# A change to a kernel

A Trainium2 kernel in Tile. Each change is traced through the code before it is run; then its result is given, and at the end why.

## The inputs

From the reference program:

~~~python
D_MODEL = 1024
BATCH = 1
SEQ = 512
DEPTH = 2
DEC_BATCH = 1
DEC_SEQ = 64
PAST_LEN = 256
CHUNK = 64
N_META = 16
D_RNN = D_MODEL
N_RNN_BLOCKS = 8
RNN_BLOCK = D_RNN // N_RNN_BLOCKS
CONV_W = 4
LRU_C = 8.0
N_HEADS = 8
HEAD_DIM = D_MODEL // (2 * N_HEADS)
V_DIM = 2 * HEAD_DIM
QK_W = N_HEADS * 2 * HEAD_DIM
D_ATT = N_HEADS * V_DIM
IN_COLS = 2 * D_RNN + 2 * QK_W + 2 * D_ATT + 2 * D_MODEL
Q_BLOCK = 128
ROPE_THETA = 10000.0
EPS = 1e-6
kernel_name = "hawk_diffattn_gated_stream_step"
F32 = jnp.float32
_drawn_inputs = setup_inputs
def setup_inputs(seed: int = 0) -> dict:
    key = jax.random.key(seed)
    ks = jax.random.split(key, 32)
    def nrm(k, shape, scale):
        return jax.random.normal(k, shape, F32) * scale
    u = jax.random.uniform(ks[12], (DEPTH, D_RNN), F32, 0.9, 0.999)
    return {
        "x_prompt": nrm(ks[0], (BATCH, SEQ, D_MODEL), 1.0),
        "x_sample": nrm(ks[1], (DEC_BATCH, DEC_SEQ, D_MODEL), 1.0),
        "cache_k": nrm(ks[2], (DEPTH, DEC_BATCH, PAST_LEN, N_HEADS, 2, HEAD_DIM), 1.0),
        "cache_v": nrm(ks[3], (DEPTH, DEC_BATCH, PAST_LEN, N_HEADS, V_DIM), 1.0),
        "state_conv": nrm(ks[4], (DEPTH, DEC_BATCH, CONV_W - 1, D_RNN), 1.0),
        "state_rnn": nrm(ks[5], (DEPTH, DEC_BATCH, D_RNN), 0.5),
        "meta_tokens": nrm(ks[6], (N_META, D_MODEL), 1.0),
        "norm_w": 1.0 + nrm(ks[7], (DEPTH, D_MODEL), 0.01),
        "w_in": nrm(ks[8], (DEPTH, D_MODEL, IN_COLS), D_MODEL ** -0.5),
        "conv_w": nrm(ks[9], (DEPTH, CONV_W, D_RNN), CONV_W ** -0.5),
        "conv_b": nrm(ks[10], (DEPTH, D_RNN), 0.01),
        "w_rg": nrm(ks[11], (DEPTH, N_RNN_BLOCKS, RNN_BLOCK, RNN_BLOCK), RNN_BLOCK ** -0.5),
        "b_rg": nrm(ks[13], (DEPTH, D_RNN), 0.01),
        "w_ig": nrm(ks[14], (DEPTH, N_RNN_BLOCKS, RNN_BLOCK, RNN_BLOCK), RNN_BLOCK ** -0.5),
        "b_ig": nrm(ks[15], (DEPTH, D_RNN), 0.01),
        "lru_lambda": jnp.log(u) - jnp.log1p(-u),
        "lambda_q1": nrm(ks[16], (DEPTH, HEAD_DIM), 0.1),
        "lambda_k1": nrm(ks[17], (DEPTH, HEAD_DIM), 0.1),
        "lambda_q2": nrm(ks[18], (DEPTH, HEAD_DIM), 0.1),
        "lambda_k2": nrm(ks[19], (DEPTH, HEAD_DIM), 0.1),
        "subln_w": 1.0 + nrm(ks[20], (DEPTH, V_DIM), 0.01),
        "w_proj_rnn": nrm(ks[21], (DEPTH, D_RNN, D_MODEL), D_RNN ** -0.5),
        "w_proj_att": nrm(ks[22], (DEPTH, D_ATT, D_MODEL), D_ATT ** -0.5),
        "w_out": nrm(ks[23], (DEPTH, D_MODEL, D_MODEL), D_MODEL ** -0.5),
        "final_norm_w": 1.0 + nrm(ks[24], (D_MODEL,), 0.01),
    }
def setup_inputs(seed=0):
    import zlib
    import numpy as np
    out = dict(_drawn_inputs(seed))
    spreads = {}
    factors = {'norm_w': 4.846,
     'b_rg': 8.0,
     'b_ig': 8.0,
     'lambda_q2': 2.682,
     'lambda_k2': 8.0,
     'subln_w': 8.0,
     'final_norm_w': 32.409,
     'cache_k': 8.0,
     'cache_v': 8.0,
     'conv_b': 4.622}
    for name, (base, spread) in spreads.items():
        noise = np.random.default_rng([zlib.crc32(name.encode()), seed]).standard_normal(out[name].shape)
        drawn = base * np.exp(spread * noise) if base else spread * noise
        out[name] = __import__('jax').numpy.asarray(drawn.astype(out[name].dtype))
    for name, factor in factors.items():
        out[name] = (out[name] * factor).astype(out[name].dtype)
    return out
~~~

## The kernel

This version passes the check below. Parts that the changes do not touch are left out, as marked.

~~~python
import math
from contextlib import ExitStack
import numpy as np
import concourse.bass as bass
import concourse.tile as tile
from concourse import mybir
from concourse._compat import with_exitstack
import concourse._compat as _compat
def _warn_once_fixed(msg, *args, **kwargs):
    kwargs.pop("level", None)
    pass
_compat.warn_once_per_call_stack = _warn_once_fixed
_compat.log.warn_once_per_call_stack = _warn_once_fixed
try:
    import concourse.bass as _b
    _b.log.warn_once_per_call_stack = _warn_once_fixed
except Exception:
    pass
FT = mybir.dt.float32
FR = mybir.dt.float32r
BF = mybir.dt.bfloat16
I32 = mybir.dt.int32
AF = mybir.ActivationFunctionType
OP = mybir.AluOpType
AX = mybir.AxisListType
D = 1024
DEPTH = 2
NS, NM, NF = 64, 16, 512
T = NS + NM + NF
PAST = 256
NH = 8
KT = 8
EPS = 1e-6
XR, ZR, QO, KO, VO, ZA, GR, GA = [i * 1024 for i in range(8)]
TW = 596
ARENA = 51
MASKED = -3.0e38
def f32(ap):
    return ap.bitcast(FT)
def type_segments(l, c0, n):
    bounds = ((0, 64, "S"), (64, 80, "M"), (80, T, "F")) if l == 0 else ((0, 16, "M"), (16, 80, "S"), (80, T, "F"))
    out = []
    for a, b, t in bounds:
        lo, hi = max(a, c0), min(b, c0 + n)
        if lo < hi:
            out.append((lo, hi - lo, t, lo - a))
    return out
CANON = {"S": 0, "M": 64, "F": 80}
def canon_segments(l, c0, n):
    if l == 0:
        return [(c0, n, c0)]
    return [(a, m, CANON[t] + i) for a, m, t, i in type_segments(l, c0, n)]
@with_exitstack
def tile_kernel(ctx, tc, I, O):
    nc = tc.nc
    V, S, P, PE, SY = nc.vector, nc.scalar, nc.gpsimd, nc.tensor, nc.sync
    ctx.enter_context(tc.manual_schedule())
    def pool(name, **kw):
        return tc.tile_pool(name=name, bufs=1, reuse_waits="tile", **kw)
    cn = ctx.enter_context(pool("cn"))
    wp = ctx.enter_context(pool("wp"))
    sm = ctx.enter_context(pool("sm"))
    ar = ctx.enter_context(pool("ar"))
    dr = ctx.enter_context(tc.tile_pool(name="dr", bufs=1, space=bass.MemoryType.DRAM))
    ps = ctx.enter_context(pool("ps", space=bass.MemoryType.PSUM))
    def blk(name, dt=FT, w=T):
        return ar.tile([128, w], dt, name=name, tag="blk", bufs=ARENA)
    def ps_d():
        return ps.tile([128, 512], FT, name="pd", bufs=2)
    def ps_t():
        return ps.tile([128, 512], FT, name="pt", bufs=3)
    def ps_s():
        return ps.tile([128, 2, 512], FT, name="pss")
    def ps_o():
        return ps.tile([128, 512], FT, name="po")
    def small(name, n, dt=FT, bufs=2):
        return sm.tile([128, n], dt, name=name, bufs=bufs)
    seq, index = [], {}
    def add(key, *loads):
        index[key] = len(seq)
        seq.append(loads)
    def col(w, c):
        return w[:, c:c + 128].rearrange("(k p) c -> p k c", p=128)
    def order_rnn():
        return ("ga0 ga1 ga2 ga3 ga4 ga5 ga6 xr0 zr0 ga7 xr1 zr1 xr2 zr2 xr3 zr3 pa0 pa1 xr4 zr4 xr5 zr5 pa2 "
                "xr6 zr6 xr7 zr7 pa3 pa4 pa5 pa6 pa7").split()
    for l in range(DEPTH):
        win = I["w_in"][l]
        for h in range(NH):
            add((l, f"A{h}"), col(win, QO + 128 * h), col(win, KO + 128 * h))
            add((l, f"B{h}"))
            add((l, f"V{h}"), col(win, VO + 128 * h))
            add((l, f"Z{h}"), col(win, ZA + 128 * h))
        for nm in order_rnn():
            c = 128 * int(nm[2:])
            add((l, nm), col(I["w_proj_att"][l], c) if nm[:2] == "pa" else col(win, {"ga": GA, "xr": XR, "zr": ZR}[nm[:2]] + c))
        for j in range(KT):
            add((l, f"gr{j}"), col(win, GR + 128 * j))
# ... lines 99 to 104 left out
    stg, wt = {}, {}
    def wdma(n):
        if n < len(seq):
            stg[n] = []
            for src in seq[n]:
                t = wp.tile([128, KT, 128], FT, name="stg", bufs=4)
                SY.dma_start(t, src)
                stg[n].append(t)
    def wparts(piece):
        n, q = divmod(piece, 2)
# ... lines 115 to 125 left out
    def whi(piece):
        n, q = divmod(piece, 2)
        if n < len(seq):
            if q == 0:
                wt[n] = [wp.tile([128, KT, 128], FR, name=x, bufs=3) for x in ("wh", "wl")]
            for src, hi, lo in wparts(piece):
                S.activation(hi, src, AF.Copy)
    def wlo(piece, E=V):
        if piece < 2 * len(seq):
            for src, hi, lo in wparts(piece):
                E.tensor_tensor(lo, src, f32(hi), op=OP.subtract)
    deferred = []
    def later(f):
        deferred.append(f)
    def flush():
        fs = deferred[:]
        deferred.clear()
        for f in fs:
            f()
    active = []
    def step():
        for g in list(active):
            try:
                next(g)
            except StopIteration:
                active.remove(g)
    upto = {}
    def ahead(f, last):
        for i in range(upto[f], last + 1):
            f(i)
        upto[f] = max(upto[f], last + 1)
    def dense(key, xs, evac, cols, hook=None, banks=(ps_d, ps_d)):
        n = index[key]
        single = len(cols) == 1
        ahead(wdma, n + 3 + single)
        wh, wl = wt[n]
        xh, xl = xs
        for hf, (c0, m) in enumerate(cols):
            p = banks[hf]()
            i = 0
            for k in range(KT):
                for a, b in ((wh, xh), (wh, xl), (wl, xh)):
                    PE.matmul(p[:, :m], a[:, k], b[k][:, c0:c0 + m], start=(i == 0), stop=(i == 23))
                    i += 1
            flush()
            if hook:
                hook(hf)
            evac(hf, c0, m, p)
            step()
            if single:
                ahead(whi, 2 * n + 5)
            ahead(wlo, 2 * n + (5 if single else hf + 3))
            ahead(whi, 2 * n + (6 if single else hf + 4))
        del wt[n]
    ALL = [(0, 296), (296, 296)]
    def live(l):
        return ALL if l == 0 else [(16, 288), (304, 288)]
    ident = cn.tile([128, 128], FT, name="ident")
    S.dma_start(ident, I["ident"])
    prm_in = blk("prm_in", w=256).rearrange("p (a b) -> p a b", a=2)
    def prow(c, r0, src, n, q=SY):
        q.dma_start(prm_in[r0:r0 + n, c, :], src)
    prow(0, 0, I["norm_w"].rearrange("l (j p) -> (l j) p", p=128), 16, S)
    xt = [[blk("xt", w=512) for _ in range(2)] for _ in range(5)]
    for g in range(2):
        gc = slice(512 * g, 512 * g + 512)
        for t in range(4):
            SY.dma_start(xt[t][g], I["x_prompt"][0, 128 * t:128 * (t + 1), gc])
        SY.dma_start(xt[4][g][:NS], I["x_sample"][0][:, gc])
        SY.dma_start(xt[4][g][NS:NS + NM], I["meta_tokens"][:, gc])
        if g == 0:
            wdma(0)
    wdma(1)
    wdma(2)
    rc = cn.tile([128, T], FT, name="rc")
    rs = cn.tile([128, T], FT, name="rs")
    rb = cn.tile([128, T], FT, name="rb")
    def load_rope(l, q):
        for k, t in enumerate((rc, rs)):
            for c, n, src in canon_segments(l, 0, T):
                q.dma_start(t[:, c:c + n], I["rope"][k][:, src:src + n])
    load_rope(0, SY)
    msk_in = blk("msk_in", w=416)
    SY.dma_start(msk_in[:2], I["msk"])
    lamin = blk("lamin", w=512).rearrange("p (a l d) -> p a l d", a=4, l=DEPTH)
    for i, nm in enumerate(("lambda_q1", "lambda_k1", "lambda_q2", "lambda_k2")):
        a = I[nm]
        SY.dma_start(lamin[:, i], bass.AP(tensor=a.tensor, offset=a.offset, ap=[[0, 128], [64, DEPTH], [1, 64]]))
    prow(0, 16, I["conv_w"].rearrange("l k (j p) -> (l k j) p", p=128), 64)
    prow(0, 80, I["conv_b"].rearrange("l (j p) -> (l j) p", p=128), 16)
# ... lines 216 to 222 left out
    ones = cn.tile([128, 128], FT, name="ones")
    V.memset(ones, 1.0)
    MAGIC = 0x5F3759DF
    def rsqrt(x, n, E=V):
        y = small("ny", 8)[:, :n]
        a = small("na", 8)[:, :n]
        b = small("nb", 8)[:, :n]
        E.tensor_scalar(y.bitcast(I32), x.bitcast(I32), -0.5, float(MAGIC), op0=OP.mult, op1=OP.add)
        E.tensor_scalar(b, x, -0.5, None, op0=OP.mult)
        for _ in range(3):
            E.tensor_tensor(a, y, y, op=OP.mult)
            E.tensor_tensor(a, a, b, op=OP.mult)
            if E is V:
                E.scalar_tensor_tensor(y, a, 1.5, y, op0=OP.add, op1=OP.mult)
            else:
                E.tensor_scalar(a, a, 1.5, None, op0=OP.add)
                E.tensor_tensor(y, y, a, op=OP.mult)
        return y
    TILES = [(80 + 128 * i, 128) for i in range(4)] + [(0, 80)]
    def rstd(ss, n=5, E=V):
        v = small("v5", 5)[:, :n]
        E.tensor_scalar(v, ss, 1.0 / D, EPS, op0=OP.mult, op1=OP.add)
        return rsqrt(v, n, E)
# ... lines 246 to 261 left out
    def set_rb(y, E=V):
        for t, (c, n) in enumerate(TILES):
            dg = sm.tile([128, 128], FT, name="dg", bufs=3)
            E.tensor_scalar(dg[:n, :n], ident[:n, :n], y[:n, t:t + 1], None, op0=OP.mult)
            p = ps_t()
            PE.matmul(p[:, :n], ones[:n, :], dg[:n, :n], start=True, stop=True)
            S.activation(rb[:, c:c + n], p[:, :n], AF.Copy)
        V.tensor_tensor(rc, rc, rb, op=OP.mult)
        V.tensor_tensor(rs, rs, rb, op=OP.mult)
    hsp = [dr.tile([KT, 128, T], FT, name=f"hsp{l}") for l in range(DEPTH)]
    prm = cn.tile([128, 2, 128], FT, name="prm")
    nw = cn.tile([128, 16], FT, name="nw")
    hb = cn.tile([128, 32], FT, name="hb")
    spc = cn.tile([128, 2, 16], FT, name="spc")
    lm = cn.tile([128, 8], FT, name="lm")
    msk = cn.tile([2, 416], BF, name="msk")
    def norm_w(l, j): return nw[:, 8 * l + j:8 * l + j + 1]
    def conv_w(l, k, j): return prm[:, 0, 16 + 32 * l + 8 * k + j:16 + 32 * l + 8 * k + j + 1]
    def conv_b(l, j): return prm[:, 0, 80 + 8 * l + j:80 + 8 * l + j + 1]
    def state_rnn(l, j): return prm[:, 1, 16 + 8 * l + j:16 + 8 * l + j + 1]
    def state_conv(l, k, j): return prm[:, 1, 32 + 24 * l + 8 * k + j:32 + 24 * l + 8 * k + j + 1]
    def half_brg(l, j): return hb[:, 8 * l + j:8 * l + j + 1]
    def half_big(l, j): return hb[:, 16 + 8 * l + j:16 + 8 * l + j + 1]
    def sp_m4(l, j): return spc[:, 0, 8 * l + j:8 * l + j + 1]
    def sp_p2(l, j): return spc[:, 1, 8 * l + j:8 * l + j + 1]
    def neg_lam(l): return lm[:, 4 + l:5 + l]
    def sub_w(l): return lm[:, 6 + l:7 + l]
    lam_init = [0.8 - 0.6 * math.exp(-0.3 * l) for l in range(DEPTH)]
    def parameter_steps():
# ... lines 291 to 330 left out
        V.tensor_scalar(hb, prm[:, 0, 96:128], 0.5, None, op0=OP.mult)
    def split(x, c0=0, name="s"):
        hi, lo = blk(name + "h", FR), blk(name + "l", FR)
        S.activation(hi[:, c0:], x[:, c0:], AF.Copy)
        later(lambda: V.tensor_tensor(lo[:, c0:], x[:, c0:], f32(hi[:, c0:]), op=OP.subtract))
        return hi, lo
# ... lines 337 to 339 left out
    ss0 = cn.tile([128, 2, 5], FT, name="ss0")
# ... lines 341 to 347 left out
    def products(k, n):
        for u, hf, p in units:
            if u == n:
                c0, m = ALL[hf]
                for i, (a, b) in enumerate(((0, hwh), (0, hwl), (1, hwh))):
                    PE.matmul(p[:, :m], wt[n][a][:, k], b[k][:, c0:c0 + m], start=(k == 0 and i == 0),
                              stop=(k == KT - 1 and i == 2))
    def squares(g):
        for t, (c, n) in enumerate(TILES):
            if t < 3:
                S.activation(junk[0][:n], xt[t][g][:n], AF.Square, accum_out=ss0[:n, g, t:t + 1])
            else:
                V.scalar_tensor_tensor(junk[1][:n], xt[t][g][:n], 1.0, xt[t][g][:n], op0=OP.mult, op1=OP.mult,
                                       accum_out=ss0[:n, g, t:t + 1])
    def rows_to_channels(k):
        g, kk = divmod(k, 4)
        ks = slice(128 * kk, 128 * kk + 128)
        pa = ps_t()
# ... lines 366 to 381 left out
        V.scalar_tensor_tensor(hwl[k], hc, norm_w(0, k), f32(hwh[k]), op0=OP.mult, op1=OP.subtract)
# ... lines 383 to 386 left out
    whi(0)
    wlo(0)
    whi(1)
    wlo(1)
    rows_to_channels(2)
    rows_to_channels(3)
    whi(2)
    whi(3)
    wlo(2, P)
    wlo(3, P)
    for k in range(4):
        products(k, 0)
# ... lines 399 to 410 left out
    whi(5)
    wlo(4)
    wlo(5)
    products(4, 0)
    products(5, 0)
    products(6, 0)
    products(7, 0)
    set_rb(y0, P)
    for k in range(4, KT):
        products(k, 1)
    del wt[0], wt[1]
    wdma(4)
    upto.update({wdma: 5, wlo: 6, whi: 6})
    def head_steps(l, h, at, AM, QF, KF, ck, cv, vT, zg, oa):
        nq_s = 80 if l == 0 else 64
        kc = at.tile([128, PAST], FT, name="kc")
        V.transpose(kc, ck.rearrange("p b j -> p (b j)"))
        yield
        ks = [at.tile([128, PAST + T], FR, name=f"ks{c}") for c in range(2)]
        qs = [blk(f"qs{c}", FR) for c in range(2)]
        ql = blk("ql", FR)
        a, b = slice(0, 64), slice(64, 128)
        def build(c):
            own, oth = (a, b) if c == 0 else (b, a)
            S.activation(ks[c][own, :PAST], kc[own], AF.Copy)
            S.activation(ks[c][own, PAST:], KF[own, :T], AF.Copy)
            S.activation(qs[c][own], QF[own], AF.Copy)
            S.activation(qs[c][oth], QF[own], AF.Copy)
            def lows():
                V.tensor_tensor(ks[c][oth, :PAST], kc[own], f32(ks[c][own, :PAST]), op=OP.subtract)
                V.tensor_tensor(ks[c][oth, PAST:], KF[own, :T], f32(ks[c][own, PAST:]), op=OP.subtract)
                V.tensor_tensor(ql[own], QF[own], f32(qs[c][own]), op=OP.subtract)
            later(lows)
        Z = at.tile([128, 2, 5], FT, name="Z", bufs=2)
        ss = at.tile([128, 5], FT, name="ss", bufs=2)
        P.memset(Z, 1.0)
        P.memset(ss, 1.0)
        AT, PT, pcs = {}, {}, {}
        def scores(p, slot, c, q0, nq, k0, n, mask):
            hi = a if c == 0 else b
            nn = max(n, 256)
            PE.matmul(p[:nq, slot, :nn], qs[c][:, q0:q0 + nq], ks[c][:, k0:k0 + nn], start=True, stop=False)
            if mask == "S":
                PE.matmul(p[:nq, slot, :n], msk[:, :80], msk[:, 80:80 + n], start=False, stop=False)
            PE.matmul(p[:nq, slot, :nn], ql[hi, q0:q0 + nq], ks[c][hi, k0:k0 + nn], start=False, stop=True)
        def combine(i, nq, n):
            rz = at.tile([128, 1], FT, name="rz", bufs=2)
            V.reciprocal(rz[:nq], Z[:nq, 1, i:i + 1])
            V.scalar_tensor_tensor(rz[:nq], rz[:nq], neg_lam(l)[:nq], Z[:nq, 0, i:i + 1], op0=OP.mult, op1=OP.mult)
            AT[i] = blk("AT")
            p0, p1 = pcs[i, 0], pcs[i, 1]
            m = NM if i < 4 else 0
            if m:
                V.scalar_tensor_tensor(AM[:, i, :m], p1[:, :m], rz, p0[:, :m], op0=OP.mult, op1=OP.add)
            V.scalar_tensor_tensor(AT[i][:nq, m:n], p1[:nq, m:n], rz[:nq], p0[:nq, m:n], op0=OP.mult, op1=OP.add)
        def S_step(i, c=None):
            if i < 4:
                q0, nq, k0, n, mask = 80 + 128 * i, 128, PAST + 64, 16 + 128 * (i + 1), "F"
            else:
                q0, nq, k0 = 0, nq_s, 0
                n, mask = (336, "S") if l == 0 else (320, None)
            p = ps_s()
            nm = at.tile([128, 2], FT, name="nm", bufs=2)
            if c is None:
                for cc in range(2):
                    scores(p, cc, cc, q0, nq, k0, n, mask)
                if mask == "F":
                    V.memset(p[:64, :, n - 64:n], MASKED)
                V.tensor_reduce(nm[:nq], p[:nq, :, :n], axis=AX.X, op=OP.max, negate=True)
                for cc in range(2):
                    pcs[i, cc] = blk("P")
                    S.activation(pcs[i, cc][:nq, :n], p[:nq, cc, :n], AF.Exp, bias=nm[:nq, cc:cc + 1],
                                 accum_out=Z[:nq, cc, i:i + 1])
                later(lambda: combine(i, nq, n))
            else:
                scores(p, 0, c, q0, nq, k0, 264, None)
                scores(p, 1, c, q0, nq, k0 + 264, 264, None)
                V.memset(p[:64, 1, 200:264], MASKED)
                V.tensor_reduce(nm[:, :1], p[:, :, :264], axis=AX.XY, op=OP.max, negate=True)
                pcs[i, c] = blk("P")
                S.activation(pcs[i, c][:, :528].rearrange("p (a b) -> p a b", a=2), p[:, :, :264], AF.Exp,
                             bias=nm[:, :1], accum_out=Z[:, c, i:i + 1])
                if c == 1:
                    later(lambda: combine(i, 128, 528))
        def T_step(i):
            t = PT[i] = at.tile([128, i + 1 if i < 4 else 3, 128], FT, name=f"PT{i}")
            A = AT[i]
            pa = ps_t()
            if i < 4:
                for j in range(i + 1):
                    PE.transpose(pa[:, 128 * j:128 * (j + 1)], A[:, 16 + 128 * j:144 + 128 * j], ident)
                S.activation(t.rearrange("p a b -> p (a b)"), pa[:, :128 * (i + 1)], AF.Copy)
            else:
                nq = nq_s
                for j in range(2):
                    PE.transpose(pa[:, 128 * j:128 * j + nq], A[:nq, 128 * j:128 * (j + 1)], ident[:nq, :nq])
                PE.transpose(pa[:nq, 256:256 + nq], A[:nq, 256:256 + nq], ident[:nq, :nq])
                pv = pa.rearrange("p (a b) -> p a b", b=128)
                S.activation(t[:, 0:2, :nq], pv[:, 0:2, :nq], AF.Copy)
                V.tensor_copy(t[:nq, 2, :nq], pv[:nq, 2, :nq])
        def PV_step(i, p):
            t, nq = PT[i], 128 if i < 4 else nq_s
            if i < 4:
                o, r = p[:, :128], slice(32 * i, 32 * i + NM)
                PE.matmul(o, PM[r], vm[r], start=True, stop=False)
                for j in range(i + 1):
                    PE.matmul(o, t[:, j], vt[:, j], start=False, stop=(j == i))
            else:
                for j in range(2):
                    PE.matmul(p[:nq, :128], t[:, j, :nq], cv[:, j], start=(j == 0), stop=False)
                PE.matmul(p[:nq, :128], t[:nq, 2, :nq], vt[:nq, 4], start=False, stop=True)
            S.activation(oraw[:nq, i], p[:nq, :128], AF.Copy)
            sq = at.tile([128, 128], FT, name="sq")
            S.activation(sq[:nq], oraw[:nq, i], AF.Square, accum_out=ss[:nq, i:i + 1])
        build(0)
        yield
        build(1)
        yield
        S_step(3, 0)
        yield
        S_step(3, 1)
        kv = at.tile([128, 38, 32], FT, name="kv")
        kvd = dr.tile([2, 608, 128], FT, name=f"kv{l}{h}")
        V.transpose(kv[:, 19:].rearrange("p a b -> p (a b)"), vT)
        yield
        S_step(2)
        V.transpose(kv[:, :19].rearrange("p a b -> p (a b)"), KF)
        yield
        for g in range(4):
            r = slice(32 * g, 32 * g + 32)
            SY.dma_start(kvd.rearrange("x (b i) c -> i (x b) c", i=32)[:, :, r], kv[r])
        S_step(1)
        T_step(3)
        yield
        vt = at.tile([128, 5, 128], FT, name="vt")
        vm = at.tile([128, 128], FT, name="vm")
        SY.dma_start(vt[:, 0:4], kvd[1, 80:T].rearrange("(j p) e -> p j e", p=128))
        SY.dma_start(vt[:80, 4], kvd[1, :80])
        for i in range(4):
            SY.dma_start(vm[32 * i:32 * i + NM], kvd[1, 64:80])
        S_step(0)
        T_step(2)
        yield
        S_step(4)
        T_step(1)
        yield
        for x, nm in enumerate("kv"):
            for a, n, br in ((64, NM + NF, "prompt"), (0, NS, "sample")):
                dst = O[f"new_{nm}_{br}"][l, 0, :, h]
                if x == 0:
                    dst = dst.rearrange("t c d -> t (c d)")
                SY.dma_start(dst, kvd[x, a:a + n])
        T_step(0)
        PM = at.tile([128, 128], FT, name="PM")
        pm = ps_t()
        PE.transpose(pm[:, :128], AM.rearrange("p a b -> p (a b)"), ident)
        S.activation(PM, pm[:, :128], AF.Copy)
        yield
        T_step(4)
        oraw = at.tile([128, 5, 128], FT, name="oraw")
        P.memset(oraw[64:, 4], 0.0)
        PV_step(3, ps_o())
        PV_step(2, ps_t())
        yield
        PV_step(1, ps_o())
        PV_step(0, ps_t())
        yield
        PV_step(4, ps_t())
        rz0 = at.tile([128, 5], FT, name="rz0", bufs=2)
        V.reciprocal(rz0, Z[:, 0])
        yield
        v = at.tile([128, 5], FT, name="vv", bufs=2)
        P.tensor_tensor(v, ss, rz0, op=OP.mult)
        P.tensor_tensor(v, v, rz0, op=OP.mult)
        P.tensor_scalar(v, v, 1.0 / 128, EPS, op0=OP.mult, op1=OP.add)
        y = rsqrt(v, 5, P)
        P.tensor_tensor(y, y, rz0, op=OP.mult)
        yield
        yield
        on = oraw
        P.tensor_tensor(on[:, 0:4], oraw[:, 0:4], y[:, 0:4].unsqueeze(2).to_broadcast([128, 4, 128]), op=OP.mult)
        P.tensor_scalar(on[:nq_s, 4], oraw[:nq_s, 4], y[:nq_s, 4:5], None, op0=OP.mult)
        yield
        ob = at.tile([128, 20, 32], FT, name="ob")
        V.transpose(ob.rearrange("p a b -> p (a b)"), on.rearrange("p a b -> p (a b)"))
        yield
        od = dr.tile([32, 20, 4, 32], FT, name=f"od{l}{h}")
        for g in range(4):
            SY.dma_start(od[:, :, g], ob[32 * g:32 * g + 32])
        yield
        o = oa[h] = blk("oa")
        c0 = 0 if l == 0 else 16
        ov = od.rearrange("r (i a) q t -> r i a (q t)", a=4)
        for g in range(4):
            SY.dma_start(o[32 * g:32 * g + 32, 80:].rearrange("r (i t) -> r i t", t=128), ov[:, :4, g])
        SY.dma_start(o[:, c0:80], ov[:, 4, :, :nq_s].rearrange("r a t -> a r t"))
        yield
        yield
        V.scalar_tensor_tensor(o[:, c0:], o[:, c0:], sub_w(l), zg[:, c0:], op0=OP.mult, op1=OP.mult)
    def head(l, h, at, AM, hw, oa, hook, after):
        ck = at.tile([128, 8, 32], FT, name="ck", bufs=2)
        kin = I["cache_k"][l, 0, :, h].rearrange("(b i) c d -> i b (c d)", i=32)
        for g in range(4):
            SY.dma_start(ck[32 * g:32 * g + 32], kin[:, :, 32 * g:32 * g + 32])
        cv = at.tile([128, 2, 128], FT, name="cv", bufs=3)
        SY.dma_start(cv, I["cache_v"][l, 0, :, h, :].rearrange("(t p) e -> p t e", p=128))
        QF, KF, vT, zt, zg = [None] * 5
        t1, t2, t3, t4 = [None] * 4
        def evac_a(hf, c0, m, p):
            nonlocal t1, t4
            if hf == 0:
                t1, t4 = blk("t1"), blk("t4")
            for a, n, cc in canon_segments(l, c0, m):
                V.tensor_tensor(t1[:, cc:cc + n], p[:, a - c0:a - c0 + n], rc[:, a:a + n], op=OP.mult)
                V.tensor_tensor(t4[:, cc:cc + n], p[:, a - c0:a - c0 + n], rs[:, a:a + n], op=OP.mult)
        def evac_b(hf, c0, m, p):
            nonlocal t2, t3, QF, KF
            if hf == 0:
                t2, t3, QF, KF = blk("t2"), blk("t3"), blk("QF"), blk("KF", w=608)
                P.memset(KF[:, T:], 0.0)
            for a, n, cc in canon_segments(l, c0, m):
                V.tensor_tensor(t2[:, cc:cc + n], p[:, a - c0:a - c0 + n], rs[:, a:a + n], op=OP.mult)
                V.tensor_tensor(t3[:, cc:cc + n], p[:, a - c0:a - c0 + n], rc[:, a:a + n], op=OP.mult)
            cs = slice(c0, c0 + m)
            for g in range(4):
                dst, r0 = (QF, KF)[g // 2], 64 * (g % 2)
                rows = slice(32 * g, 32 * g + 32)
                P.tensor_tensor(dst[r0:r0 + 32, cs], t1[rows, cs], t2[rows, cs], op=OP.subtract)
                P.tensor_tensor(dst[r0 + 32:r0 + 64, cs], t3[rows, cs], t4[rows, cs], op=OP.add)
        def evac_v(hf, c0, m, p):
            nonlocal vT
            if hf == 0:
                vT = blk("vT", w=608)
                P.memset(vT[:, T:], 0.0)
            for a, n, cc in canon_segments(l, c0, m):
                V.tensor_tensor(vT[:, cc:cc + n], p[:, a - c0:a - c0 + n], rb[:, a:a + n], op=OP.mult)
        def evac_z(hf, c0, m, p):
            nonlocal zt, zg
            if hf == 0:
                zt, zg = blk("zt"), blk("zg")
            silu(zt, zg, c0, m, p)
        if l == 0 and h == 0:
            def evac_ab(hf):
                if hf == 0:
                    ahead(whi, 7)
                    ahead(wlo, 6)
                    active.append(parameter_steps())
                for i, (c0, m) in enumerate(ALL):
                    (evac_a, evac_b)[hf](i, c0, m, units[2 * hf + i][2])
            dense((l, f"V{h}"), hw, evac_v, ALL, evac_ab, (ps_o, ps_t))
            for k in range(KT):
                SY.dma_start(hsp[0][k], hcs[k])
            hcs.clear()
        elif hook:
            held = []
            def hold(hf, c0, m, p):
                held.append((hf, c0, m, p))
            def evac_ab(hf, c0, m, p):
                hold(hf, c0, m, p)
                if hf == 0:
                    after()
                    for x in held[:2]:
                        evac_a(*x)
                else:
                    for x in held[2:]:
                        evac_b(*x)
            dense((l, f"A{h}"), hw, hold, ALL, hook)
            two = ps_s()
            dense((l, f"B{h}"), hw, evac_ab, ALL, None, (lambda: two[:, 0], lambda: two[:, 1]))
            dense((l, f"V{h}"), hw, evac_v, ALL)
        else:
            dense((l, f"A{h}"), hw, evac_a, ALL)
            dense((l, f"B{h}"), hw, evac_b, ALL)
            dense((l, f"V{h}"), hw, evac_v, ALL)
        dense((l, f"Z{h}"), hw, evac_z, live(l))
        active.append(head_steps(l, h, at, AM, QF, KF, ck, cv, vT, zg, oa))
    def silu(zt, zg, c0, m, p):
        cs = slice(c0, c0 + m)
        V.tensor_tensor(zt[:, cs], p[:, :m], rb[:, cs], op=OP.mult)
        S.activation(zg[:, cs], zt[:, cs], AF.Tanh, scale=0.5)
        later(lambda: V.scalar_tensor_tensor(zg[:, cs], zg[:, cs], 1.0, zt[:, cs], op0=OP.add, op1=OP.mult))
    def rnn_steps(l, j, xb, zg, orr, NSt, rp):
        def rblk(name, dt=FT):
            return rp.tile([128, TW], dt, name=name, tag="r", bufs=9)
        gw = rp.tile([128, 2, 128], FT, name="gw", bufs=2)
        SY.dma_start(gw[:, 0], I["w_rg"][l, j])
        SY.dma_start(gw[:, 1], I["w_ig"][l, j])
        xc = rblk("xc")
        P.tensor_scalar(xc, xb[:, 0:TW], conv_w(l, 0, j), conv_b(l, j), op0=OP.mult, op1=OP.add)
# ... lines 700 to 705 left out
        gh = rp.tile([128, 2, 128], FR, name="gh", bufs=2)
        gl = rp.tile([128, 2, 128], FR, name="gl", bufs=2)
        xh, xl = rblk("xh", FR), rblk("xl", FR)
        S.activation(xh, xc, AF.Copy)
        S.activation(gh, gw, AF.Copy)
        P.tensor_tensor(gl, gw, f32(gh), op=OP.subtract)
        yield
        V.tensor_tensor(xl, xc, f32(xh), op=OP.subtract)
        yield
        tg = []
        for g, bias in ((0, half_brg(l, j)), (1, half_big(l, j))):
            p = ps_s()
            for i, (w, x) in enumerate(((gh, xh), (gh, xl), (gl, xh))):
                for hf in range(2):
                    PE.matmul(p[:, hf, :298], w[:, g], x[:, 298 * hf:298 * hf + 298], start=(i == 0), stop=(i == 2))
            t = rblk(f"tg{g}")
            S.activation(t.rearrange("p (a b) -> p a b", a=2), p[:, :, :298], AF.Tanh, bias=bias, scale=0.5)
            tg.append(t)
            yield
        v, u = tg
        e, q, a = rblk("e"), rblk("q"), v
        S.activation(e, v, AF.Exp, bias=sp_m4(l, j), scale=sp_m4(l, j))
        S.activation(v, v, AF.Tanh, bias=sp_p2(l, j), scale=sp_p2(l, j))
        S.activation(q, v, AF.Sqrt)
        V.scalar_tensor_tensor(u, u, 1.0, xc, op0=OP.add, op1=OP.mult)
        yield
        V.scalar_tensor_tensor(a, e, 1.0, v, op0=OP.add, op1=OP.mult)
        P.tensor_scalar(a, a, -1.0, 1.0, op0=OP.mult, op1=OP.add)
        yield
        V.scalar_tensor_tensor(e, e, 1.0, q, op0=OP.add, op1=OP.mult)
        yield
        V.scalar_tensor_tensor(u, e, 0.5, u, op0=OP.mult, op1=OP.mult)
        hs = e
        yield
        V.tensor_tensor_scan(hs[:, 0:528], a[:, 0:528], u[:, 0:528], 0.0, op0=OP.mult, op1=OP.add)
        V.tensor_tensor_scan(hs[:, 531:595], a[:, 531:595], u[:, 531:595], state_rnn(l, j), op0=OP.mult, op1=OP.add)
        P.tensor_copy(NSt[:, 0, 24 + j:25 + j], hs[:, 527:528])
        P.tensor_copy(NSt[:, 1, 24 + j:25 + j], hs[:, 594:595])
        yield
        o = orr[j] = blk("or")
        for c, n, t0 in (((0, 64, 531), (64, 528, 0)) if l == 0 else ((16, 64, 531), (80, 512, 16))):
            V.scalar_tensor_tensor(o[:, c:c + n], hs[:, t0:t0 + n], 0.5, zg[:, c:c + n], op0=OP.mult, op1=OP.mult)
    def split_steps(xs, out, c0, name, per=1):
        for i in range(KT):
            out[i] = split(xs[i], c0, name)
            xs[i] = None
            if i % per == per - 1:
                yield
    hw = (hwh, hwl)
    hook = after = None
    for l in range(DEPTH):
        last = l == DEPTH - 1
        lc0 = 0 if l == 0 else 16
        oa, orr = [None] * KT, [None] * KT
        oas, ors = [None] * KT, [None] * KT
        ats = ExitStack()
        at = ats.enter_context(pool(f"at{l}"))
        AM = at.tile([128, 4, 32], FT, name="AM")
        P.memset(AM, 0.0)
        for h in range(NH):
            head(l, h, at, AM, hw, oa, hook, after)
            hook = after = None
        tga = [None] * KT
        ready, rp, rps = [], None, ExitStack()
        NSt = None
        def chains():
            done, since = 0, 99
            while done < KT:
                since += 1
                if ready and since >= 4:
                    active.append(rnn_steps(l, *ready.pop(0), orr, NSt, rp))
                    done, since = done + 1, 0
                yield
        for nm in order_rnn():
            j = int(nm[2:])
            if nm.startswith("ga"):
                def evac(hf, c0, m, p):
                    if hf == 0:
                        tga[j] = blk("tg")
                    cs = slice(c0, c0 + m)
                    V.tensor_tensor(tga[j][:, cs], p[:, :m], rb[:, cs], op=OP.mult)
                    S.activation(tga[j][:, cs], tga[j][:, cs], AF.Tanh, scale=0.5)
                dense((l, nm), hw, evac, live(l))
            elif nm.startswith("pa"):
# ... lines 790 to 794 left out
                def evac(hf, c0, m, p):
                    cs = slice(c0, c0 + m)
                    V.scalar_tensor_tensor(tga[j][:, cs], tga[j][:, cs], 1.0, p[:, :m], op0=OP.add, op1=OP.mult)
                dense((l, nm), oax, evac, live(l))
            elif nm.startswith("xr"):
                base = {"M": 3, "F": 19, "S": 534}
# ... lines 801 to 805 left out
                def evac(hf, c0, m, p):
                    for a, n, ty, i in type_segments(l, c0, m):
                        V.tensor_tensor(xb[:, base[ty] + i:base[ty] + i + n], p[:, a - c0:a - c0 + n], rb[:, a:a + n],
                                        op=OP.mult)
                dense((l, nm), hw, evac, ALL)
            else:
                zt, zg = None, None
                def evac(hf, c0, m, p):
                    nonlocal_z(hf)
                    silu(zz[0], zz[1], c0, m, p)
                zz = [None, None]
                def nonlocal_z(hf):
                    if hf == 0:
                        zz[0], zz[1] = blk("zt"), blk("zg")
                dense((l, nm), hw, evac, live(l))
                ready.append((j, xb, zz[1]))
            if rp is None and not active:
                ats.close()
                rp = rps.enter_context(pool(f"rp{l}"))
                NSt = rp.tile([128, 2, 32], FT, name="NSt")
                active.append(chains())
                active.append(split_steps(oa, oas, lc0, "oa"))
        del oax
        def states_out():
            yield
            p = ps_t()
            PE.transpose(p[:64, :128], NSt.rearrange("p a b -> p (a b)"), ident)
            no = rp.tile([64, 128], FT, name="no")
            S.activation(no, p[:64, :128], AF.Copy)
            for t, nm in enumerate(("prompt", "sample")):
                SY.dma_start(O["new_conv_" + nm][l, 0].rearrange("k (j p) -> (k j) p", p=128), no[32 * t:32 * t + 24])
                SY.dma_start(O["new_rnn_" + nm][l, 0].rearrange("(j p) -> j p", p=128), no[32 * t + 24:32 * t + 32])
            rps.close()
        tgr = [None] * KT
        stage = 0
        for j in range(KT):
            def evac(hf, c0, m, p):
                if hf == 0:
                    tgr[j] = blk("tg")
                cs = slice(c0, c0 + m)
                V.tensor_tensor(tgr[j][:, cs], p[:, :m], rb[:, cs], op=OP.mult)
                S.activation(tgr[j][:, cs], tgr[j][:, cs], AF.Tanh, scale=0.5)
            dense((l, f"gr{j}"), hw, evac, live(l))
            if stage == 0 and not active:
                stage = 1
                active.append(states_out())
                active.append(split_steps(orr, ors, lc0, "or", 2))
        assert stage == 1
        assert not active
        flush()
        orx = ([x[0] for x in ors], [x[1] for x in ors])
        mh, ml = [], []
        for j in range(KT):
            def evac(hf, c0, m, p):
                if hf == 0:
                    mh.append(blk("mh", FR))
                    ml.append(blk("ml", FR))
                cs = slice(c0, c0 + m)
                x, y = tgr[j], tga[j]
                V.scalar_tensor_tensor(x[:, cs], x[:, cs], 1.0, p[:, :m], op0=OP.add, op1=OP.mult)
                V.tensor_tensor(y[:, cs], x[:, cs], y[:, cs], op=OP.add)
                S.activation(mh[j][:, cs], y[:, cs], AF.Copy, scale=0.5)
                lo = (lambda y, hi, lo: lambda: V.scalar_tensor_tensor(lo, y, 0.5, f32(hi), op0=OP.mult, op1=OP.subtract))(
                    y[:, cs], mh[j][:, cs], ml[j][:, cs])
                later(lo)
            dense((l, f"pr{j}"), orx, evac, live(l))
        flush()
        acc = blk("acc")
        if not last:
            load_rope(l + 1, SY)
        hos = {}
        def load_h(part, j):
            if j == KT:
                part, j = part + 1, 0
            if part < (2 if last else 1):
                hos[part, j] = blk("ho")
                c0, m = ((16, 320), (336, 256))[part] if last else (0, T)
                SY.dma_start(hos[part, j][:, c0:c0 + m], hsp[l][j][:, c0:c0 + m])
        load_h(0, 0)
        if not last:
            hwh, hwl = [], []
            for j in range(KT):
# ... lines 888 to 915 left out
            def hook(hf, acc=acc):
                if hf == 0:
                    yy.append(sums([acc], TILES))
        else:
            fin = ctx.enter_context(pool("fin"))
            Y = fin.tile([128, 5, D], FT, name="Y")
            fwr = fin.tile([8, 128], FT, name="fwr")
            SY.dma_start(fwr, I["final_norm_w"].rearrange("(j p) -> j p", p=128))
            fw = fin.tile([128, 8], FT, name="fw")
# ... lines 925 to 928 left out
            def to_tokens(j, x, tiles):
                p = ps_t()
                for i, (t, c) in enumerate(tiles):
                    n = 64 if t == 4 else 128
                    PE.transpose(p[:n, 128 * i:128 * (i + 1)], x[:, c:c + n], ident)
                t = tiles[0][0]
                S.activation(Y[:, t:t + 2, 128 * j:128 * (j + 1)], p[:, :256].rearrange("p (a b) -> p a b", b=128), AF.Copy)
                if len(tiles) == 3:
                    V.tensor_copy(Y[:64, 4, 128 * j:128 * (j + 1)], p[:64, 256:384])
            def token_step(j, x, tiles):
                to_tokens(j, x, tiles)
                yield
            def scale_out(t, y, i, E, q, c):
                n = 64 if t == 4 else 128
                if E is S:
                    S.activation(Y[:n, t, c], Y[:n, t, c], AF.Copy, scale=y[:n, i:i + 1])
                else:
                    E.tensor_scalar(Y[:n, t, c], Y[:n, t, c], y[:n, i:i + 1], None, op0=OP.mult)
                dst = O["y_prompt"][0, 128 * t:128 * (t + 1), c] if t < 4 else O["y_sample"][0][:, c]
                q.dma_start(dst, Y[:n, t, c])
            def first_out(xs, tiles):
                yield
                y = sums(xs, [(c, 64 if t == 4 else 128) for t, c in tiles])
                yield
                for i, (t, c) in enumerate(tiles):
                    scale_out(t, y, i, V, SY, slice(0, D))
                    yield
# ... lines 956 to 985 left out
_INS = ["x_prompt", "x_sample", "cache_k", "cache_v", "state_conv", "state_rnn", "meta_tokens", "norm_w", "w_in",
        "conv_w", "conv_b", "w_rg", "b_rg", "w_ig", "b_ig", "lru_lambda", "lambda_q1", "lambda_k1", "lambda_q2",
        "lambda_k2", "subln_w", "w_proj_rnn", "w_proj_att", "w_out", "final_norm_w"]
_OUTS = [("y_prompt", (1, 512, 1024)), ("y_sample", (1, 64, 1024)), ("new_k_prompt", (2, 1, 528, 8, 2, 64)),
# ... lines 990 to 992 left out
def _constants():
# ... lines 994 to 998 left out
    rope = np.stack([np.tile(np.cos(ang), (4, 1)), np.tile(np.sin(ang), (4, 1))]).astype(np.float32)
# ... lines 1000 to 1006 left out
def kernel(**inputs):
# ... lines 1008 to 1010 left out
    arrays, I, O = {}, {}, {}
    data = {name: np.ascontiguousarray(inputs[name]) for name in _INS}
    data.update(_constants())
    for name, a in data.items():
        arrays[f"in_{name}_dram"] = a
        I[name] = nc.dram_tensor(f"in_{name}_dram", a.shape, mybir.dt.from_np(a.dtype), kind="ExternalInput").ap()
    for name, shape in _OUTS:
        O[name] = nc.dram_tensor(f"out_{name}_dram", shape, FT, kind="ExternalOutput").ap()
# ... lines 1019 to 1023 left out
~~~

## The check

Each version is built for the chip and then run in the instruction-level simulator with its race detector on. The run must end, and the outputs must be finite and agree with the reference within bounds. A version can fail by a data race, a semaphore race, a deadlock, NaN or inf, wrong values, a read of memory that it has not written, or a refusal by the build. The simulator fills memory that was never written with NaN and refuses most reads of bytes that still belong to an earlier tile. Tile gives a tile its slot at its first write; tiles of one tag take their slots in the order in which the code first writes them, while other ready work may be reordered; a deadlock over slots is found when the kernel is built. The race detector takes semaphore waits and drains, with what follows from them, as order. Queue order serves between TensorE's matmuls and transposes, except in the row-tile case below; on another engine it does not order a compute instruction's write after an earlier compute instruction's read, whatever the distance. It also counts as data races, when nothing orders them, two engines on one PSUM bank and 32-partition quadrant, reads included; two matmuls from different row tiles of one tiling mode into one bank and quadrant; and two Pool instructions in which different Q7 cores both read or both write the same 16 partitions, the cores being counted from each operand's start partition. A wait on an engine's compute instruction covers its earlier compute instructions. Most reads of SBUF or PSUM bytes last written under another tensor's name are refused, padding included.

## Change 1, to the kernel above

~~~diff
--- before.py
+++ after.py
@@ -33,7 +33,7 @@
 EPS = 1e-6
 XR, ZR, QO, KO, VO, ZA, GR, GA = [i * 1024 for i in range(8)]
 TW = 596
-ARENA = 51
+ARENA = 49
 MASKED = -3.0e38
 def f32(ap):
     return ap.bitcast(FT)
@@ -82,8 +82,8 @@
     def col(w, c):
         return w[:, c:c + 128].rearrange("(k p) c -> p k c", p=128)
     def order_rnn():
-        return ("ga0 ga1 ga2 ga3 ga4 ga5 ga6 xr0 zr0 ga7 xr1 zr1 xr2 zr2 xr3 zr3 pa0 pa1 xr4 zr4 xr5 zr5 pa2 "
-                "xr6 zr6 xr7 zr7 pa3 pa4 pa5 pa6 pa7").split()
+        return ("ga0 ga1 ga2 ga3 ga4 ga5 ga6 ga7 xr0 zr0 xr1 zr1 xr2 zr2 xr3 zr3 xr4 zr4 pa0 pa1 xr5 zr5 pa2 "
+                "xr6 zr6 pa3 xr7 zr7 pa4 pa5 pa6 pa7").split()
     for l in range(DEPTH):
         win = I["w_in"][l]
         for h in range(NH):
@@ -493,29 +493,28 @@
                 if c == 1:
                     later(lambda: combine(i, 128, 528))
         def T_step(i):
-            t = PT[i] = at.tile([128, i + 1 if i < 4 else 3, 128], FT, name=f"PT{i}")
-            A = AT[i]
+            n = 128 * (i + 1)
+            V.transpose(AB[:, 2 * i * (i + 1):2 * (i + 1) * (i + 2)].rearrange("p a b -> p (a b)"), AT[i][:, 16:16 + n])
+        def T_sample():
+            nq, A = nq_s, AT[4]
             pa = ps_t()
+            for j in range(2):
+                PE.transpose(pa[:, 128 * j:128 * j + nq], A[:nq, 128 * j:128 * (j + 1)], ident[:nq, :nq])
+            PE.transpose(pa[:nq, 256:256 + nq], A[:nq, 256:256 + nq], ident[:nq, :nq])
+            pv = pa.rearrange("p (a b) -> p a b", b=128)
+            t = PT[4] = at.tile([128, 3, 128], FT, name="PT4")
+            S.activation(t[:, 0:2, :nq], pv[:, 0:2, :nq], AF.Copy)
+            V.tensor_copy(t[:nq, 2, :nq], pv[:nq, 2, :nq])
+        def PV_step(i, p):
+            nq = 128 if i < 4 else nq_s
             if i < 4:
-                for j in range(i + 1):
-                    PE.transpose(pa[:, 128 * j:128 * (j + 1)], A[:, 16 + 128 * j:144 + 128 * j], ident)
-                S.activation(t.rearrange("p a b -> p (a b)"), pa[:, :128 * (i + 1)], AF.Copy)
-            else:
-                nq = nq_s
-                for j in range(2):
-                    PE.transpose(pa[:, 128 * j:128 * j + nq], A[:nq, 128 * j:128 * (j + 1)], ident[:nq, :nq])
-                PE.transpose(pa[:nq, 256:256 + nq], A[:nq, 256:256 + nq], ident[:nq, :nq])
-                pv = pa.rearrange("p (a b) -> p a b", b=128)
-                S.activation(t[:, 0:2, :nq], pv[:, 0:2, :nq], AF.Copy)
-                V.tensor_copy(t[:nq, 2, :nq], pv[:nq, 2, :nq])
-        def PV_step(i, p):
-            t, nq = PT[i], 128 if i < 4 else nq_s
-            if i < 4:
+                j0 = i * (i + 1) // 2
                 o, r = p[:, :128], slice(32 * i, 32 * i + NM)
                 PE.matmul(o, PM[r], vm[r], start=True, stop=False)
                 for j in range(i + 1):
-                    PE.matmul(o, t[:, j], vt[:, j], start=False, stop=(j == i))
+                    PE.matmul(o, PT[0][:, j0 + j], vt[:, j], start=False, stop=(j == i))
             else:
+                t = PT[4]
                 for j in range(2):
                     PE.matmul(p[:nq, :128], t[:, j, :nq], cv[:, j], start=(j == 0), stop=False)
                 PE.matmul(p[:nq, :128], t[:nq, 2, :nq], vt[:nq, 4], start=False, stop=True)
@@ -540,7 +539,11 @@
             r = slice(32 * g, 32 * g + 32)
             SY.dma_start(kvd.rearrange("x (b i) c -> i (x b) c", i=32)[:, :, r], kv[r])
         S_step(1)
+        AB = at.tile([128, 40, 32], FT, name="AB")
         T_step(3)
+        yield
+        S_step(0)
+        T_step(2)
         yield
         vt = at.tile([128, 5, 128], FT, name="vt")
         vm = at.tile([128, 128], FT, name="vm")
@@ -548,9 +551,6 @@
         SY.dma_start(vt[:80, 4], kvd[1, :80])
         for i in range(4):
             SY.dma_start(vm[32 * i:32 * i + NM], kvd[1, 64:80])
-        S_step(0)
-        T_step(2)
-        yield
         S_step(4)
         T_step(1)
         yield
@@ -566,7 +566,16 @@
         PE.transpose(pm[:, :128], AM.rearrange("p a b -> p (a b)"), ident)
         S.activation(PM, pm[:, :128], AF.Copy)
         yield
-        T_step(4)
+        pd = dr.tile([32, 40, 4, 32], FT, name=f"pd{l}{h}")
+        for g in range(4):
+            SY.dma_start(pd[:, :, g], AB[32 * g:32 * g + 32])
+        T_sample()
+        yield
+        PT[0] = at.tile([128, 10, 128], FT, name="PT")
+        for g in range(4):
+            SY.dma_start(PT[0][32 * g:32 * g + 32], pd.rearrange("r (j m) q t -> r j m (q t)", m=4)[:, :, g])
+        yield
+        yield
         oraw = at.tile([128, 5, 128], FT, name="oraw")
         P.memset(oraw[64:, 4], 0.0)
         PV_step(3, ps_o())
~~~

### Trace

**1. The diff in order.**
- `ARENA` goes from 51 to 49: the slot count of tag "blk" in pool `ar`.
- `order_rnn`: ga7 moves before xr0, xr4/zr4 move before pa0, and pa3 moves between zr6 and xr7. Both `seq` and the layer loop use this list.
- `T_step`: one `V.transpose` of `AT[i]` into a slice of `AB`. `T_sample` takes over the PE transposes for i = 4 (`ps_t`, `PT4`).
- `PV_step`: reads `PT[0][:, j0 + j]`, or `PT[4]`.
- `AB` [128, 40, 32] is new in `at`. S_step(0)/T_step(2) move ahead of the `vt`/`vm` loads.
- `pd` is a new DRAM tile. Four stores, four loads into "PT" [128, 10, 128], and three more yields.

**2. The transposed layout.** `AB` slices: i=0 is 0:4, i=1 is 4:12, i=2 is 12:24, i=3 is 24:40, which cover all 40 blocks. The DVE transposes 32×32 blocks, as the Trainium skill says under VectorE, so AB[32g+r, b, c] = A[32g+c, 16+32b+r]. The stores give pd[r, b, g, c] the same value. The load with m = g puts pd[r, 4j+g, q, t] at PT[32g+r, j, 32q+t], which is key 128j+32g+r and query 32q+t. `j0 = i * (i + 1) // 2` gives 0, 1, 3, 6, a quarter of the slice starts. The values are right.

**3. Who writes first?** AT[3] is read at 16:528. `combine` writes `AT[i][:nq, m:n]` with m=16, n=528, and for i=0 it writes 16:144. The combine for S_step(0) is flushed before the next step, and T_step(0) comes two steps later. `AB` is complete before its stores, and four 32-row loads fill every partition of PT. No unwritten byte is read.

**4. Single-buffer tiles across heads.** Each head advances eight steps per following head. New numbering: T_step(3) 7, vt load 9, T_step(0) 10, pd and T_sample 11, PT load 12, PV 14 to 16, norm 17, `on` 19, `ob` 20, `o` 22, last line 24.
- `AB` lives 7–11, PT 12–15, PT4 11–16 and oraw 14–20, each under eight steps.
- vt lives 9–16 and the next write is at 17. ks lives 2–9 and the next write is at 10.
- `ss` (two buffers) lives 2–17 and is reused at 18.
- `cv` (three buffers) is last read at the end of head h+2's Z dense, and head h+3 loads it after that.

All close.

**5. Space.** Removed: PT0–PT3, 512+1024+1536+2048 = 5120 bytes. Added: PT 5120 and AB 5120. `ARENA` returns 2×2432 = 4864 (widest blk is 608 fp32). Net +256.

Visible totals after the change:
- ar: 49×2432 = 119168.
- wp: 4×4096 + 6×4096 = 40960.
- cn: about 10376.
- at: about 39520.
- sm: about 1800, with left-out lines unknown.

The sum is about 211824 against about 208 KiB. It appears to fit. Hidden tiles keep this from being certain.

**6. Timing of the RNN phase.** Count dense halves from the end of head 7. Head 7 now ends at half 24, the second half of the twelfth dense, zr1. `rp` opens there. The splits of `oa` take halves 25–32, and pa0 is dense 19, so `oas` is ready. Chains are appended at 25, 29, 33, 37, 41, 45, then 51 when zr6 (dense 25) is ready. zr7 is dense 28 (halves 55–56), so chain 7 can only be appended at 57. The gr denses begin at 65, so the assertions still have room.

**7. Does 49 slots hold the arena?** Count tiles whose last reader is still to come, at half 55, the first evacuation of zr7:
- `hw`: hwh and hwl, 16, still needed by `dense((l, f"gr{j}"), hw, ...)`.
- `oas`: 8 hi and 8 lo, 16, needed until pa7, since every pa dense reads all eight k.
- `tga`: 8, read in the pr phase.
- For j = 0..6, either `zg` or the `orr[j]` that replaces it: 7.
- `xb` of j = 7: 1, first read by chain 7 after half 57.
- New `zt` and `zg` of j = 7: 2.

The sum is 16+16+8+7+1+2 = 50.

**8. Is a term counted twice or released earlier?** xb6 is excluded: chain 6 reads it from half 52. A pa dense rewrites `tga[j]` in place and frees nothing; the moved pa3 leaves `oas` live for pa4–pa7. `orr[j]` is not freed before the `split_steps` in the gr loop. The allocations of `xb` (lines 801–805) and of layer 0's `hwh` are left out. xb0 is written before `rp` opens, and a separate `xb` buffer of about 2.4 KB would not fit the room left in step 5; sixteen hw tiles fit even less. Both therefore belong to "blk".

The old order gives the same count at its zr7. That stays within 51, so the count agrees with the passing constant.

**9. Can the fiftieth tile wait?** `silu` writes zt7 as the 49th, then `S.activation(zg[:, cs], zt[:, cs], AF.Tanh, scale=0.5)` asks for another slot.
- zt7 is released only by the deferred product that reads zg7.
- xb7 is released by chain 7, whose output needs zg7 and whose start follows zr7.
- An older `zg` is released only by writing an `orr`, which needs a blk slot later in the tag's order.
- `oas` is released after pa7, and `hw` after gr7. Both follow on the PE behind zr7's second half, whose evacuation follows this one.

No release precedes the request, so the wait is circular.

**10. Other points.** At zr6 the count is at least 40+7+1+1 = 49, already full, and an `orr` landing there would also exceed it (hidden yields in rnn_steps decide). The gr phase peaks near 16+8+16+8 = 48 and fits.

**11. Weighing.** The transposed path through `pd` is sound, and the buffer lifetimes close. The fault met first is the arena: zr7 needs a fiftieth blk slot in both layers, and nothing that can run frees one. The forecast is a slot deadlock found at build. The remaining doubt is the left-out allocation lines.

Verdict before the run: it deadlocks (chance of passing: 22 in 100).

### Result

The version deadlocked.

~~~text
DeadlockException: Deadlock detected!
Tile or_6286 (needed by I-6287, InstTensorScalarPtr from kernel.py::756) is waiting for a slot of tag 'blk' of pool 'ar' (bufs=49); all of that tag's slots are held by hwh_143, hwh_144, hwh_145, hwh_146, hwh_147, hwh_148, hwh_149, hwh_150, hwl_151, hwl_152, hwl_153, hwl_154, hwl_155, hwl_156, hwl_157, hwl_158, oah_5500, oah_5534, oah_5578, oah_5615, oah_5659, oah_5694, oah_5745, oah_5783, oal_5501, oal_5535, oal_5579, oal_5616, oal_5660, oal_5695, oal_5746, oal_5784, or_6102, tg_4296, tg_4435, tg_4536, tg_4667, tg_4796, tg_4917, tg_5001, tg_5094, xb_5798, xb_6152, zg_5420, zg_5575, zg_5742, zg [cut]
Tile stg_6440 (needed by I-6441, InstDMACopy from kernel.py::111) is waiting for a slot of tag 'stg' (without tag= or offset=, a tile's tag is its name) of pool 'wp' (bufs=4); all of that tag's slots are held by stg_6074, stg_6158, stg_6255, stg_6338.
If the tiles on a line above must be live at the same time, raise bufs= for their tag or give some of them another tag.
  line 1028, in kernel: with tile.TileContext(nc) as tc:
~~~

## Trying a fix

`or_6286` wants a "blk" slot while 49 are held: 16 `hwh`/`hwl`, 16 `oah`/`oal`, eight `tg`, `or_6102`, `xb_5798`, `xb_6152`, three printed `zg`; the cut tail hides three. Likely this is chain 1 during zr5, earlier than trace step 7's zr7: the tail would be two more `zg` and a `zt`. Its own `zg` is freed only by the product that fills this output. The `stg` wait follows. `ARENA = 49` set it off. Writing the product into `zg` removes the transient, but zr7 still needs 40 base tiles, eight gates, `xb` 7, `zt` and likely `xb` 6: 51. Their bytes can come from `at`: `AB` ends at step 11, `PT` runs 12 to 15, and the next head's `AB` follows that read, so one slot serves both.

~~~diff
--- before.py
+++ after.py
@@ -34,5 +34,5 @@
 XR, ZR, QO, KO, VO, ZA, GR, GA = [i * 1024 for i in range(8)]
 TW = 596
-ARENA = 49
+ARENA = 51
 MASKED = -3.0e38
 def f32(ap):
@@ -540,5 +540,5 @@
             SY.dma_start(kvd.rearrange("x (b i) c -> i (x b) c", i=32)[:, :, r], kv[r])
         S_step(1)
-        AB = at.tile([128, 40, 32], FT, name="AB")
+        AB = at.tile([128, 40, 32], FT, name="AB", tag="PT")
         T_step(3)
         yield
@@ -752,5 +752,5 @@
         P.tensor_copy(NSt[:, 1, 24 + j:25 + j], hs[:, 594:595])
         yield
-        o = orr[j] = blk("or")
+        o = orr[j] = zg
         for c, n, t0 in (((0, 64, 531), (64, 528, 0)) if l == 0 else ((16, 64, 531), (80, 512, 16))):
             V.scalar_tensor_tensor(o[:, c:c + n], hs[:, t0:t0 + n], 0.5, zg[:, c:c + n], op0=OP.mult, op1=OP.mult)
~~~

Chain outputs need no slot, and the counted peak is 51, at zr7. Sharing saves 5120 bytes and two slots cost 4864, so the printed space equals that of the passing kernel. The gate is overwritten element by element after its only other use, and the four loads rewrite all of `PT`. The remaining risks are the left-out lifetime of `xb` and a fault after the RNN phase that the deadlock hid. A pass is likely. Chance of passing: 84 in 100.

The patched version passed the check.

The run confirms that the patched version builds and agrees with the reference; it was not run on a chip. It cures the shortage by taking demand away and adding slots. No run tested the three hunks apart, so the peak of 51, which rests on the left-out reads of `xb`, is not proven. It gives up the smaller `ARENA`, and the next head's first write of `AB` now waits for the last read of `PT`.

## Why change 1 failed

The rule, from the message: tiles of one tag that must be live together each need a slot, and a request fails when every release that could serve it depends on that request. In `o = orr[j] = blk("or")` the output was asked for before its gate's last read. Before the change `ARENA = 51`, with the old order of the denses, left room for that moment's extra tile.

On a chip. The build stops while the instructions are being ordered, so no program exists and nothing reaches a chip.

The trace in hindsight. The forecast held, and step 9 names the deciding link, "An older `zg` is released only by writing an `orr`", but the place is wrong. Step 11's "zr7 needs a fiftieth blk slot" is not the fault met first: the build stopped at a chain output with one earlier `or` held, likely during zr5. Step 10 came nearest, with an `orr` landing at zr6. A count at zr5 gives 40 base tiles, five `zg`, two `xb`, one `zt` and one `or`, 49 in all, so or1 would be the fiftieth; two of the `zg` and the `zt` are inferred, since the message is cut there.

Step 8 inferred from left-out lines that `xb` and `hwh` are in "blk"; the message shows both there. Its ground for excluding xb6, "chain 6 reads it from half 52", tells when the reads begin, not when they end. If they go on past half 55, zr7 holds 51 tiles, which the patched version still has room for.

To carry over. When a change cuts a shared tag's slots or reorders the work that uses them, count live tiles wherever a tile of that tag is requested, chain outputs as well as evacuations, since an output allocated before its input's last read needs one extra slot for a moment.
